# A change to a kernel

A Trainium2 kernel in raw Bass. Each change is traced through the code before it is run; then its result is given, and at the end why.

## The inputs

From the reference program:

~~~python
D_MODEL = 1024
BATCH = 1
SEQ = 512
DEPTH = 2
N_A_LAYERS = max(1, DEPTH // 2)
N_B_LAYERS = DEPTH - N_A_LAYERS
SSM_GROUP = 16
SSM_GROUPS = D_MODEL // SSM_GROUP
SSM_STATE = 64
STEP_MIN = 1e-3
STEP_MAX = 1e-1
N_HEADS = 16
QK_NOPE_DIM = 64
QK_ROPE_DIM = 32
QK_DIM = QK_NOPE_DIM + QK_ROPE_DIM
V_DIM = 64
Q_LORA_RANK = 384
KV_LORA_RANK = 256
ROPE_THETA = 10000.0
Q_BLOCK = 128
D_FF = -(-8 * D_MODEL // (3 * 256)) * 256
EPS = 1e-6
NEG_INF = -1e30
HEAD_DIM = 64
D_MIX = D_MODEL
HA = (D_MIX // 2) // (2 * HEAD_DIM)
HB = (D_MIX // 4) // HEAD_DIM
HC = (D_MIX // 4) // HEAD_DIM
WA = HA * 2 * HEAD_DIM
WB = HB * HEAD_DIM
WC = HC * HEAD_DIM
ROT_DIM = HEAD_DIM // 4
ROPE_THETA_2 = 500000.0
LN_EPS = 1e-5
SUBLN_EPS = 1e-5
DEEPNORM_ALPHA = (2 * DEPTH) ** 0.25
DEEPNORM_BETA = (8 * DEPTH) ** -0.25
SPLIT_SIZES = (WA, WA, WA, WA, WB, WB, WB, HB, WB, WC, WC, WC, WC)
VALUE_SEGMENTS = (2, 6, 11)
D_IN = sum(SPLIT_SIZES)
_drawn_inputs = setup_inputs
def setup_inputs(seed=0):
    out = dict(first_inputs(seed))
    for name, value in second_inputs(seed + 1).items():
        if name != "x":
            out[name + "_2"] = value
    return out
def setup_inputs(seed=0):
    import zlib
    import numpy as np
    out = dict(_drawn_inputs(seed))
    spreads = {}
    factors = {'mix_norm': 5.955,
     'ffn_norm': 2.876,
     'ssm_lambda_re': 8.0,
     'ssm_b_re': 3.227,
     'ssm_b_im': 3.226,
     'ssm_c_re': 3.194,
     'ssm_c_im': 3.221,
     'kv_in_norm': 8.0,
     'mla_kv_a_norm': 8.0,
     'mla_k_nope_norm': 8.0,
     'mla_k_rope_norm': 8.0,
     'mla_q_a_norm': 8.0,
     'mla_q_nope_norm': 8.0,
     'mla_q_rope_norm': 8.0,
     'ln_in_g_2': 2.726,
     'b_forget_2': 52.044,
     'lambda_q1_2': 2.934,
     'lambda_k1_2': 2.923,
     'lambda_q2_2': 8.0,
     'lambda_k2_2': 2.732,
     'subln_g_2': 8.0}
    for name, (base, spread) in spreads.items():
        noise = np.random.default_rng([zlib.crc32(name.encode()), seed]).standard_normal(out[name].shape)
        drawn = base * np.exp(spread * noise) if base else spread * noise
        out[name] = jnp.asarray(drawn.astype(out[name].dtype))
    for name, factor in factors.items():
        out[name] = (out[name] * factor).astype(out[name].dtype)
    return out
~~~

## The kernel

This version passes the check below. Parts that the changes do not touch are left out, as marked.

~~~python
import math
from contextlib import ExitStack
import numpy as np
import concourse.bass as bass
from concourse import mybir
F32 = mybir.dt.float32
F32R = mybir.dt.float32r
I32 = mybir.dt.int32
ACT = mybir.ActivationFunctionType
ALU = mybir.AluOpType
AX = mybir.AxisListType.X
P = 128
S = 512
D = 1024
KD = D // P
# ... lines 16 to 23 left out
NH, DN, DR, DV = 16, 64, 32, 64
KQ, KKV = 3, 2
# ... lines 26 to 54 left out
HEAD = 64
BLOCKS_B = [("q", 0), ("k", 0), ("v", 0), ("v", 1), ("q", 1), ("k", 1)]
for _p in range(1, NH // 2):
    BLOCKS_B += [("q", 2 * _p), ("q", 2 * _p + 1)] + [("k", _p + 1)] * (_p + 1 < NH // 2)
AT_B = {kind: n for n, kind in enumerate(BLOCKS_B)}
class Steps:
    def __init__(self, eng, sem):
        self.eng, self.sem, self.base, self.k = eng, sem, 0, 0
# ... lines 63 to 92 left out
        self.nc, self.base, self.size, self.at = nc, base, size, 0
# ... lines 94 to 101 left out
def build(nc, x_in, pos, vec, con, ssm_par, ssm_b, ssm_c, ssm_d, w_in, w_glu, w_gu0, w_dn0, w_a, w_q, w_k, w_v, w_o, w_gu1, w_dn1,
# ... lines 103 to 105 left out
    at = 0
# ... lines 107 to 115 left out
        st = Stage(name, at, turns, pattern, w, first)
# ... lines 117 to 120 left out
    tiles = {}
    n = 0
    for st in order:
        tiles[st.name] = n
# ... lines 125 to 132 left out
    xT = everywhere.tensor("xT", [P, KD, S])
# ... lines 134 to 143 left out
    acc = common.tensor("acc", [P, S])
    sd = common.tensor("sd", [P, S])
# ... lines 146 to 166 left out
    def column(name, k=0):
        return vecs[:, VEC[name] + k:VEC[name] + k + 1]
# ... lines 169 to 191 left out
    core = Region(nc, shared.base, 32 * KB)
# ... lines 193 to 221 left out
    ropeT = mla.tensor("ropeT", [P, S])
    pos_at = mla.base + mla.at
    posI = mla.tensor("posI", [P, S], I32)
    kst = [[mla.tensor(f"kst{p}{s}", [P, S]) for s in range(2)] for p in range(2)]
# ... lines 226 to 264 left out
    def out_bank(layer, n):
        return banks[(tiles[f"out{layer}"] + n) % 4 if n else 7][:, :]
    def exchanged(n):
        return sq[:, 1, :] if n % 2 else acc[:, :]
    def q_scale(slot):
        return -0.125 if slot < 6 else 1.0
    def value_bank(layer, half, j):
        return banks[4 + j if half else (tiles[f"out{layer}"] + j) % 4][:, :]
    def half_of(side):
        return slice(side * HEAD, (side + 1) * HEAD)
    lam_par = common.tensor("lam_par", [HEAD, 8])
    wbf = common.tensor("wbf", [P, 2, KD * 4])
# ... lines 277 to 282 stand in the diff
    def latent(n):
        return lat[:, n * S:(n + 1) * S]
    u_dram = nc.dram_tensor("u_dram", (NG, GK, CH, NCH), F32, kind="Internal").ap()
# ... lines 286 to 289 left out
    def x_square(k):
        return T[:, k, :] if k < 4 else (sq[:, 0, :], sq[:, 1, :], acc[:, :], sd[:, :])[k - 4]
# ... lines 292 to 299 left out
    with ExitStack() as ctx:
        sems = {}
        def sem(name):
            if name not in sems:
                sems[name] = ctx.enter_context(nc.semaphore(name))
            return sems[name]
        banks = [ctx.enter_context(nc.psum_tensor(f"bank{n}", [P, S], F32)) for n in range(8)]
        w_loaded = [sem(f"w_loaded{n}") for n in range(4)]
        w_high, w_split, w_used, evicted = sem("w_high"), sem("w_split"), sem("w_used"), sem("evicted")
# ... lines 309 to 312 left out
        def _(sp):
            def load(st, i, u):
                kts, k0 = st.pattern[u]
# ... lines 316 to 325 left out
                sp.dma_start(raw[:, slot, 0:kts * P], source[rows, col:col + kts * P]).then_inc(w_loaded[slot], 16)
# ... lines 327 to 392 left out
            for j in range(KD):
                sp.wait_ge(sem("ln_h"), 8 * 2 + j + 1)
                sp.dma_start(out[j * P:(j + 1) * P, :], xT[:, j, :]).then_inc(sem("out_written"), 16)
            sp.wait_ge(sem("out_written"), 16 * KD)
        @block.gpsimd
        def _(pool):
            step = Steps(pool, sem("pool_steps"))
            def make_v(q):
# ... lines 401 to 410 left out
                nc.gpsimd.tensor_tensor(v1, v1, t, ALU.subtract).then_inc(sem("v_ready"), 1)
# ... lines 412 to 465 left out
            for j in range(KD):
                pool.wait_ge(sem("x_perm"), j + 1)
                nc.gpsimd.tensor_copy(xT[:, j, :].rearrange("p (c m) -> p c m", m=CH),
                                      T[:, j % 4, :].rearrange("p (m c) -> p c m", m=CH)).then_inc(x_ready, 1)
# ... lines 470 to 477 stand in the diff
                    slot = n if n < 4 else n + 4
                    pool.wait_ge(evicted, tiles[f"qk{layer}"] + n + 5)
                    if n >= 2:
                        pool.wait_ge(sem("roped"), 8 * layer + n - 1)
# ... lines 482 to 487 stand in the diff
                pool.memset(ck_exact[:, :].bitcast(F32), 1.0).then_inc(sem("rows_one"), 1)
                pool.wait_ge(sem("rows_one"), 2 * layer + 2)
# ... lines 490 to 498 left out
                for p in range(2):
# ... lines 500 to 503 left out
                        add_later(side, 0, SOFF[2] + P, sp[:, side, SOFF[3]:SOFF[3] + P]).then_inc(sem("stick_later"), 1)
                    for side in range(2):
                        pool.wait_ge(sem("stick_soft"), 12 * layer + 6 * p + side + 3)
# ... lines 507 to 512 stand in the diff
                v = u + 2
                if v >= st.n:
                    v -= st.n
                    if not last:
                        i = i + 1
                    elif st.name in following:
                        st, i = following[st.name], 0
                    else:
                        return
                split_high(st, i, v)
            def split_high(st, i, u):
                b, kts = st.block(i, u), st.pattern[u][0]
                act.wait_ge(w_loaded[(st.base + u) % 4], st.landed(i, u))
                act.wait_ge(w_used, b + 1)
                nc.scalar.activation(wh[:, (st.base + u) % 2, 0:kts * P], raw[:, (st.base + u) % 4, 0:kts * P],
                                     ACT.Copy).then_inc(w_high, 1)
            step = Steps(act, sem("act_steps"))
            def output_high(pair):
                act.wait_ge(sem("pair_out"), pair + 1)
                nc.scalar.activation(kvH[:, pair, :], banks[6][:, :], ACT.Copy).then_inc(sem("ot_high"), 1)
            def prepare(n, k, gain, hi):
                act.wait_ge(x_ready, 8 * (n - 1) + k + 1)
                nc.scalar.activation(hi[:, k, :], xT[:, k, :], ACT.Identity, scale=column(gain, k)).then_inc(high_ready, 1)
                act.wait_ge(sem("sq_used"), 8 * n + k - 1)
                nc.scalar.activation(sq[:, k % 2, :], xT[:, k, :], ACT.Square).then_inc(sq_ready, 1)
            def deviation(n, scale, eps):
                nc.scalar.preload_act_table(ACT.Sqrt)
                act.wait_ge(stat_ready, n + 1)
                nc.scalar.activation(sd[:, :], banks[7][:, :], ACT.Sqrt, scale=scale, bias=tiny[:, eps:eps + 1]).then_inc(sd_ready, 1)
            def inverse_root(o, bank, scale, made, eps=0):
                step(nc.scalar.activation(o, bank, ACT.Ln, scale=scale, bias=tiny[0:o.shape[0], eps:eps + 1]))
                nc.scalar.activation(o, o, ACT.Exp, scale=-0.5).then_inc(made, 1)
# ... lines 545 to 547 left out
            nc.scalar.activation(sm[:, SM["step"], :], par[:, 2, :], ACT.Exp).then_inc(sem("factors_ready"), 1)
# ... lines 549 to 552 left out
            for k in range(KD):
                act.wait_ge(sem(f"x_loaded{k // 2}"), 16)
                nc.scalar.activation(xH[:, k, :], xT[:, k, :], ACT.Identity, scale=column("mix0", k)).then_inc(high_ready, 1)
                if k == 1:
                    act.wait_ge(sem("angle_ready"), 1)
# ... lines 558 to 561 left out
            def x_squares(ks):
                for k in ks:
                    nc.scalar.activation(x_square(k), xT[:, k, :], ACT.Square).then_inc(sq_ready, 1)
            def copy_w(q, hs):
                for h in hs:
# ... lines 567 to 569 left out
                    nc.scalar.activation(WM[:, h // 2, (h % 2) * 4:(h % 2) * 4 + 4, :].rearrange("p a b -> p (a b)"),
                                         banks[4 + h % 2][:, :], ACT.Copy).then_inc(sem("w_ready"), 1)
# ... lines 572 to 616 left out
            def turned_high(q):
                for t in range(2):
                    k = 2 * q + t
                    act.wait_ge(sem("z_turned"), k + 1)
                    nc.scalar.activation(zH[:, k, :], z_bank(t)[:, :], ACT.Copy).then_inc(sem("z_high"), 1)
# ... lines 622 to 655 left out
            def feed_forward(layer, n):
                deviation(n, 1.0 / D, 0)
                st = stages[f"gu{layer}"]
                def gate_up(i, last):
                    for u in range(st.n):
                        ahead(st, i, u, last)
                        if u % 2:
# ... lines 663 to 666 left out
                            nc.scalar.activation(hidH[:, bass.ds(2 * i + u // 2, 1), :].rearrange("p o n -> p (o n)"),
                                                 T[:, 3, :], ACT.Copy).then_inc(sem("hid_high"), 1)
                repeat(act, st.turns, gate_up)
            def ahead_only(name):
                st = stages[name]
                repeat(act, st.turns, lambda i, last: [ahead(st, i, u, last) for u in range(st.n)])
            def probs(H, s, j):
# ... lines 674 to 676 left out
                nc.scalar.activation(Pb[s][:, POFF[j]:POFF[j] + n], banks[j % 2][:, 0:n], ACT.Exp, scale=-1.0,
# ... lines 678 to 687 left out
            st = stages["a"]
            for k in range(KD):
                if k == KD // 2:
# ... lines 691 to 696 stand in the diff
                inverse_root(o[:, :], banks[5 + n][:, :], scale, sem("latroot_ready"))
            def latent_high(n):
# ... lines 699 to 726 stand in the diff
            def query_squares(h):
                u = AT_B["q", h]
                act.wait_ge(w_used, st.base + u + 3)
                nc.scalar.activation(T[:, 0, :], banks[2][:, :], ACT.Square).then_inc(sem("qsq_ready"), 1)
            def key_squares(pair):
                u = AT_B["k", pair]
                act.wait_ge(w_used, st.base + u + 3)
                nc.scalar.activation(T[:, 2, :], banks[3][:, :], ACT.Square).then_inc(sem("ksq_ready"), 1)
# ... lines 735 to 737 left out
            def key_root(pair):
                act.wait_ge(sem("kstat_ready"), pair + 1)
                inverse_root(acc[:, :], banks[7][:, :], 1.0, sem("rk_ready"))
            def store_values(m):
                half, j = m // 4, m % 4
                act.wait_ge(sem("v_made"), m + 1)
                nc.scalar.activation(Vm[:, j, half * S:(half + 1) * S], value_parts(m), ACT.Copy).then_inc(sem("v_got"), 1)
# ... lines 745 to 800 left out
            nc.scalar.activation(wbfH[:, :, :], wbf[:, :, :], ACT.Copy).then_inc(sem("small_ready"), 1)
# ... lines 802 to 809 left out
            def layer_norm(m, name, last=False):
                st = stages[name]
                blocks = 3 if name.startswith("dn") else 1
                nc.scalar.preload_act_table_set("natural_log_exp_and_others")
                def centred_square(n):
                    at = CENTRED.index(n)
                    act.wait_ge(sem("ln_centred"), 8 * m + at + 1)
                    if at >= 4:
                        act.wait_ge(sem("ln_sq_used"), 7 * m + at - 3)
                    nc.scalar.activation(squares[at % 4], xT[:, n, :], ACT.Square).then_inc(sem("ln_sq"), 1)
                for n in range(KD):
                    for b in range(blocks):
                        if n < KD - 1 or b < blocks - 1:
                            ahead(st, n // 4, n % 4 * blocks + b, n >= 4)
                    if n == 2:
                        act.wait_ge(sem("ln_part"), m + 1)
                        nc.scalar.activation(sd[:, :], banks[7][:, :], ACT.Copy, scale=1.0 / (2 * P)).then_inc(sem("ln_mean"), 1)
# ... lines 827 to 833 stand in the diff
                for k in range(KD):
                    act.wait_ge(sem("ln_scaled"), 8 * m + k + 1)
                    if last:
                        nc.scalar.activation(xT[:, k, :], xT[:, k, :], ACT.Identity, bias=column(shift, k)).then_inc(sem("ln_h"), 1)
                        continue
                    nc.scalar.activation(xH[:, k, :], xT[:, k, :], ACT.Identity, bias=column(shift, k)).then_inc(sem("ln_high"), 1)
                    if k == 4:
                        ahead(st, 1, 4 * blocks - 1, True)
            def evict(st, i, u, to, func=ACT.Copy):
                ahead(st, i, u, i == st.turns - 1)
                act.wait_ge(w_used, st.block(i, u) + 3)
                return nc.scalar.activation(to, banks[(tiles[st.name] + u) % 4][:, :], func)
            layer_norm(0, "dn1")
            for layer in range(2):
                st = stages[f"qk{layer}"]
                for n in range(8):
# ... lines 850 to 852 left out
                    nc.scalar.activation(qk[:, slot, :], banks[(tiles[st.name] + n) % 4][:, :], ACT.Copy, scale=q_scale(slot))\
                      .then_inc(evicted, 1)
# ... lines 855 to 881 left out
                def evict_mixed(u):
# ... lines 883 to 885 left out
                    nc.scalar.activation(to, banks[2 + u % 2 if u < 12 else 7][:, :], ACT.Copy,
                                         scale=q_scale(slot) if kind == "qk" else 1.0).then_inc(sem("mixed_evicted"), 1)
# ... lines 888 to 899 left out
                def pair_square(h):
# ... lines 901 to 903 left out
                    nc.scalar.activation(sq[:, h % 2, :], banks[6][:, :], ACT.Square).then_inc(sem("pair_square"), 1)
# ... lines 905 to 917 left out
                def gated_high(f):
                    act.wait_ge(sem("gated"), 8 * layer + f + 1)
                    nc.scalar.activation(gH[:, f, :], T[:, f % 4, :], ACT.Copy).then_inc(sem("gated_high"), 1)
# ... lines 921 to 989 left out
        def _(dve):
            step = Steps(dve, sem("dve_steps"))
            def ahead(st, i, u, last):
                v = u + 2
                if v >= st.n:
                    v -= st.n
                    if not last:
                        i = i + 1
                    elif st.name in following:
                        st, i = following[st.name], 0
                    else:
                        return
                split_low(st, i, v)
            def split_low(st, i, u):
                b, kts, s = st.block(i, u), st.pattern[u][0], (st.base + u) % 2
                dve.wait_ge(w_high, b + 1)
                nc.vector.tensor_tensor(wl[:, s, 0:kts * P], raw[:, (st.base + u) % 4, 0:kts * P],
                                        wh[:, s, 0:kts * P].bitcast(F32), ALU.subtract).then_inc(w_split, 1)
            def prepare(n, k, gain, hi, lo, made=None):
                dve.wait_ge(high_ready, (8 * n + k + 1) if made is None else made)
                nc.vector.scalar_tensor_tensor(lo[:, k, :], xT[:, k, :], column(gain, k), hi[:, k, :].bitcast(F32),
                                               ALU.mult, ALU.subtract).then_inc(h_ready, 1)
# ... lines 1012 to 1028 left out
            dve.sem_inc(evicted, 4)
# ... lines 1030 to 1046 left out
            def reduced(o, angle, phase, t):
                step(nc.vector.tensor_scalar(t, angle, phase, 1 / TWO_PI, ALU.add, ALU.mult))
                step(nc.vector.tensor_scalar(t, t, ROUND, ROUND, ALU.add, ALU.subtract))
                step(nc.vector.scalar_tensor_tensor(o, t, -PI_A, angle, ALU.mult, ALU.add))
                step(nc.vector.scalar_tensor_tensor(o, t, -PI_B, o, ALU.mult, ALU.add))
                step(nc.vector.scalar_tensor_tensor(o, t, -PI_C, o, ALU.mult, ALU.add))
                step(nc.vector.tensor_scalar(o, o, phase, PI_IN, ALU.add, ALU.min))
                return nc.vector.tensor_scalar(o, o, -PI_IN, None, ALU.max)
# ... lines 1055 to 1060 left out
            reduced(v("carg"), v("lis"), math.pi / 2, v("t")).then_inc(sem("angle_ready"), 1)
# ... lines 1062 to 1137 left out
            def x_low(k):
                dve.wait_ge(high_ready, k + 1)
                nc.vector.scalar_tensor_tensor(xL[:, k, :], xT[:, k, :], column("mix0", k), xH[:, k, :].bitcast(F32),
                                               ALU.mult, ALU.subtract).then_inc(h_ready, 1)
            def next_block(n):
                ahead(st, n // 4, n % 4, n >= 4)
            def take_input(j):
# ... lines 1145 to 1148 left out
                dve.sem_inc(evicted, 1)
# ... lines 1150 to 1183 left out
            def turned_low(q):
                for t in range(2):
                    k = 2 * q + t
                    dve.wait_ge(sem("z_high"), k + 1)
                    nc.vector.tensor_tensor(zL[:, k, :], z_bank(t)[:, :], zH[:, k, :].bitcast(F32), ALU.subtract).then_inc(h_ready, 1)
# ... lines 1189 to 1224 left out
            for i in range(st.turns):
                for u in range(st.n):
                    ahead(st, i, u, i == st.turns - 1)
                    if u % 2:
# ... lines 1229 to 1231 left out
                        dve.sem_inc(evicted, 2)
# ... lines 1233 to 1236 left out
            def feed_forward(layer, n):
                inverse(n)
                st = stages[f"gu{layer}"]
                def gate_up(i, last):
                    for u in range(st.n):
# ... lines 1242 to 1244 left out
                        if u % 2 == 0:
                            step(nc.vector.tensor_tensor(T[:, 0, :], bank(st, u), R[:, :], ALU.mult))
                            dve.sem_inc(evicted, 1)
# ... lines 1248 to 1250 left out
                        dve.sem_inc(evicted, 1)
# ... lines 1252 to 1262 left out
            for i in range(st.turns):
                for u in range(st.n):
                    ahead(st, i, u, i == st.turns - 1)
                    if u % 3 == 2:
# ... lines 1267 to 1270 left out
                        nc.vector.tensor_tensor(T[:, j % 4, :], bank(st, u // 3), xT[:, j, :], ALU.add).then_inc(sem("x_perm"), 1)
                        dve.wait_ge(sem("x_perm"), j + 1)
                        dve.sem_inc(evicted, 1)
# ... lines 1274 to 1299 left out
            for k in range(KD):
                if k == KD // 2:
                    ahead(st, 0, 0, True)
                dve.wait_ge(sem("kv_high"), k + 1)
# ... lines 1304 to 1309 stand in the diff
                    gain = column("q_a", n) if n < KQ else column("kv_a", n - KQ) if n < 5 else column("k_rope")
                    scale = qst[0] if n < KQ else qst[1] if n < 5 else root
# ... lines 1312 to 1338 stand in the diff
            top, bottom = slice(0, DN), slice(DN, P)
            scale = 1.0 / math.sqrt(DN + DR)
            dve.wait_ge(sem("rope_table"), 2)
            nc.vector.tensor_tensor(T[:, 3, :], latent(5), ropeT[:, :], ALU.mult).then_inc(sem("krope_part"), 1)
            ahead(st, 0, 1, True)
            dve.wait_ge(sem("krope_part"), 1)
            step(nc.vector.memset(ropeT[0:DN, :], 1.0))
            step(nc.vector.memset(qtab[1][DN:P, :], 1.0))
            for to, table, gain in ((qtab[0], ropeT, "q_even"), (qtab[1], qtab[1], "q_odd")):
                step(nc.vector.tensor_scalar(to[:, :], table[:, :], column(gain), -scale, ALU.mult, ALU.mult))
            dve.wait_ge(sem("krope_folded"), 1)
            def rope_rows(p):
                step(nc.vector.tensor_copy(kst[p][0][bottom, :], banks[6][bottom, :]))
                step(nc.vector.tensor_copy(kst[p][1][top, :], banks[6][top, :]))
# ... lines 1353 to 1383 left out
            def output_low(pair):
                dve.wait_ge(sem("ot_high"), pair + 1)
                nc.vector.tensor_tensor(kvL[:, pair, :], banks[6][:, :], kvH[:, pair, :].bitcast(F32), ALU.subtract).then_inc(h_ready, 1)
            for h in range(NH):
                pair, s = h // 2, h % 2
                if h:
# ... lines 1390 to 1395 stand in the diff
                take_sums(h, slice(3, 4))
                share_probs(h, 3)
                if pair and s:
                    output_low(pair - 1)
                if s == 0 and 1 <= pair < NH // 2 - 1:
                    head_keys(pair + 1)
                if h + 2 < NH:
                    head_queries(h + 2)
                if s and pair + 2 < NH // 2:
                    ahead(st, 0, AT_B["k", pair + 2], True)
                if h + 1 < NH:
                    row_least(h + 1, 2)
# ... lines 1408 to 1415 stand in the diff
                for j in range(KD):
                    for b in range(blocks):
                        ahead(st, j // 4, j % 4 * blocks + b, j >= 4)
                    dve.wait_ge(w_used, st.block(j // 4, j % 4 * blocks + blocks - 1) + 3)
                    step(nc.vector.tensor_tensor(xT[:, j, :], bank(st, j % 4), xT[:, j, :], ALU.add))
                    dve.sem_inc(evicted, 1)
                    dve.sem_inc(x_ready, 1)
                    after(j)
            output_low(NH // 2 - 1)
# ... lines 1425 to 1427 left out
            nc.vector.tensor_tensor(wbfL[:, :, :], wbf[:, :, :], wbfH[:, :, :].bitcast(F32), ALU.subtract).then_inc(sem("small_split"), 1)
            add_to_x("w_o", lambda j: prepare(3, j, "ffn1", xH, xL))
            dve.wait_ge(sem("small_ready"), 2)
            for layer in range(2):
                e = 8 + 2 * layer
                step(nc.vector.tensor_tensor(tiny[:, 20 + layer:21 + layer], tiny[:, e + 1:e + 2], tiny[:, e:e + 1], ALU.subtract))
                step(nc.vector.tensor_scalar(tiny[:, 20 + layer:21 + layer], tiny[:, 20 + layer:21 + layer], -LAM_INIT[layer], None, ALU.add))
                step(nc.vector.tensor_scalar(tiny[:, 22 + layer:23 + layer], column(f"subln{layer}"), 1.0 - LAM_INIT[layer], None, ALU.mult))
            feed_forward(1, 3)
            def layer_norm(m, name, bank_of, last=False):
                gain, shift = (("ln_in_g", "ln_g0", "ln_g1")[m], ("ln_in_b", "ln_b0", "ln_b1")[m])
                st = stages[name]
                blocks = 3 if name.startswith("dn") else 1
                def block_ahead(n, b):
                    ahead(st, n // 4, n % 4 * blocks + b, n >= 4)
                def centred(ins):
                    ins.then_inc(sem("ln_centred"), 1)
                    dve.wait_ge(sem("ln_centred"), 8 * m + CENTRED.index(made) + 1)
                def add_square(n):
                    at = CENTRED.index(n)
                    dve.wait_ge(sem("ln_sq"), 8 * m + at + 1)
# ... lines 1449 to 1453 left out
                    dve.wait_ge(sem("ln_sq_used"), 7 * m + at + 1)
                for n in range(KD):
# ... lines 1456 to 1476 left out
                    for b in range(blocks - 1):
                        block_ahead(n, b)
                    dve.wait_ge(w_used, st.block(n // 4, n % 4 * blocks + blocks - 1) + 3)
# ... lines 1480 to 1488 left out
                    dve.sem_inc(evicted, 1)
                    if n == 1:
                        step(nc.vector.tensor_tensor(acc[:, :], xT[:, 0, :], xT[:, 1, :], ALU.add))
                        dve.sem_inc(sem("ln_sum"), 1)
                    if n < KD - 1:
                        block_ahead(n, blocks - 1)
                def level(k):
# ... lines 1496 to 1527 stand in the diff
                dve.wait_ge(sem("ln_h"), 8 * m + 8)
            layer_norm(0, "dn1", lambda n: banks[(tiles["dn1"] + n) % 4][:, :])
            for layer in range(2):
                lam, sub_gain = tiny[:, 20 + layer:21 + layer], tiny[:, 22 + layer:23 + layer]
                st = stages[f"qk{layer}"]
                def rope(n):
# ... lines 1534 to 1537 left out
                    step(nc.vector.tensor_tensor(sd[:, :], exchanged(n), rope_sin, ALU.mult))
                    step(nc.vector.tensor_tensor(tile, tile, rope_cos, ALU.mult))
                    nc.vector.tensor_tensor(tile, tile, sd[:, :], ALU.add).then_inc(sem("roped"), 1)
# ... lines 1541 to 1606 left out
                def gated_low(f):
                    dve.wait_ge(sem("gated_high"), 8 * layer + f + 1)
                    nc.vector.tensor_tensor(gL[:, f, :], T[:, f % 4, :], gH[:, f, :].bitcast(F32), ALU.subtract).then_inc(h_ready, 1)
# ... lines 1610 to 1662 left out
        def _(pe):
            def product(st, i, u, hi, lo, bank, first=True, last=True, tile_ready=None, between=None):
                s, (kts, k0) = (st.base + u) % 2, st.pattern[u]
                pe.wait_ge(w_split, st.block(i, u) + 5)
                for kt in range(kts):
# ... lines 1668 to 1675 stand in the diff
                    ins = nc.tensor.matmul(bank, wl[:, s, w], hi[:, k, :], start=False, stop=last and kt == kts - 1)
                ins.then_inc(w_used, 1)
            def project(name, hi, lo, tile_ready=None, after_first=None):
                st = stages[name]
                def turn(i, first=False):
                    for u in range(st.n):
                        pe.wait_ge(evicted, tiles[name] + st.n * i + u + 1)
                        product(st, i, u, hi, lo, banks[(tiles[name] + u) % 4][:, :],
# ... lines 1684 to 1686 left out
                if tile_ready:
                    turn(0, first=True)
                    repeat(pe, st.turns - 1, lambda i, last: turn(i + 1))
                else:
                    repeat(pe, st.turns, lambda i, last: turn(i))
            def statistic(n):
                pe.wait_ge(acc_from, 8 * n + 8)
                nc.tensor.matmul(banks[7][:, :], const("ones"), acc[:, :], start=True, stop=True).then_inc(stat_ready, 1)
# ... lines 1695 to 1706 left out
            def lags(q):
# ... lines 1708 to 1712 left out
                if q == 1:
                    pe.wait_ge(evicted, KD + 3)
# ... lines 1715 to 1723 left out
            def states(q):
# ... lines 1725 to 1728 left out
                else:
                    pe.wait_ge(evicted, KD + 2)
# ... lines 1731 to 1738 left out
            def outputs(q):
                pe.wait_ge(h_ready, KD + 2 * q)
                if q == 0:
                    pe.wait_ge(evicted, KD + 4)
# ... lines 1743 to 1779 left out
            for n in range(KD):
                if n:
                    pe.wait_ge(evicted, (2, 3, 4, 6, 7, 7, 8)[n - 1])
# ... lines 1783 to 1825 left out
            for u in range(2, st.n):
                pe.wait_ge(evicted, tiles["w_glu"] + u + 1)
                product(st, 0, u, zH, zL, glu_bank(0, u))
            def glu_turn(i, last):
                for u in range(st.n):
                    pe.wait_ge(evicted, tiles["w_glu"] + st.n * (i + 1) + u + 1)
                    product(st, i + 1, u, zH, zL, glu_bank(1, u))
            repeat(pe, st.turns - 1, glu_turn)
            def part_mean(m):
                pe.wait_ge(sem("ln_sum"), 2 * m + 1)
                nc.tensor.matmul(banks[7][:, :], const("ones"), acc[:, :], start=True, stop=True).then_inc(sem("ln_part"), 1)
            def feed_forward(layer, n, h):
# ... lines 1838 to 1840 left out
                def turn(i, last):
                    for u in range(st.n):
                        kts, k0 = st.pattern[u]
                        pe.wait_ge(sem("hid_split"), KF * layer + k0 + kts)
                        tile = tiles[name] + u // 3
                        if u % 3 == 0:
                            pe.wait_ge(evicted, tiles[name] + 4 * i + u // 3 + 1)
# ... lines 1848 to 1890 left out
            def latent_mean(n):
                group = ((0, 1, 2), (3, 4), (5,))[n]
                pe.wait_ge(sem("latsq_ready"), group[-1] + 1)
                if n == 2:
                    pe.wait_ge(sd_ready, 3)
                    pe.wait_ge(sem("means_loaded"), 16)
                for m in group:
                    ins = nc.tensor.matmul(banks[5 + n][:, :], mean_of("mean_even") if n == 2 else const("ones"), latent_square(m),
                                           start=m == group[0], stop=m == group[-1])
                ins.then_inc(sem("latstat_ready"), 1)
            st = stages["a"]
            for u in range(6):
                if u == KQ:
                    pe.wait_ge(sem("kv_low"), KD)
# ... lines 1905 to 1916 stand in the diff
                product(st, 0, AT_B["q", h], cqH, cqL, banks[2][:, :])
            def pair_keys(pair):
                pe.wait_ge(sem("kv_used"), pair + 1)
                product(st, 0, AT_B["k", pair], cvH, cvL, banks[3][:, :])
            def query_mean(h):
                pe.wait_ge(sem("qsq_ready"), h + 1)
                if h:
                    pe.wait_ge(sem("rq_ready"), h)
                    pe.wait_ge(sem("rk_ready"), min(h // 2 + 1, NH // 2))
# ... lines 1926 to 1934 left out
            def values(m):
# ... lines 1936 to 1942 left out
                for kt in range(KKV):
# ... lines 1944 to 1946 left out
                    ins = nc.tensor.matmul(o, cvL[:, kt, rows], wh[:, b % 2, w], start=False, stop=kt == KKV - 1)
# ... lines 1948 to 1952 left out
            def output_part(u, ks):
                b = st_o.base + u
                if ks[0] == 0:
                    pe.wait_ge(sem("q_used"), NH + 1)
                    pe.wait_ge(sem("kv_used"), NH // 2 + 1)
                    pe.wait_ge(w_split, b + 5)
                o = banks[(tiles["w_o"] + u) % 4][:, :]
# ... lines 1960 to 1962 left out
                    nc.tensor.matmul(o, wh[:, b % 2, w], kvH[:, k, :], start=k == 0, stop=False)
                    nc.tensor.matmul(o, wh[:, b % 2, w], kvL[:, k, :], start=False, stop=False)
                    ins = nc.tensor.matmul(o, wl[:, b % 2, w], kvH[:, k, :], start=False, stop=k == KD - 1)
# ... lines 1966 to 1971 stand in the diff
            pair_keys(0)
            values(0)
            query_mean(0)
            values(1)
            key_mean(0)
# ... lines 1977 to 1982 stand in the diff
            values(5)
            scores(0, 0)
            values(6)
# ... lines 1986 to 1993 left out
            for h in range(NH):
                pair, s = h // 2, h % 2
                if h + 2 < NH:
                    head_queries(h + 2)
                if h == NH - 2:
# ... lines 1999 to 2021 left out
            for u in range(2, KD):
                pe.wait_ge(evicted, tiles["w_o"] + u + 1)
# ... lines 2024 to 2026 left out
            def layer_norm(m):
# ... lines 2028 to 2030 left out
                nc.tensor.matmul(banks[7][:, :], const("ones"), xT[:, KD - 1, :], start=False, stop=True).then_inc(sem("ln_delta"), 1)
                nc.tensor.matmul(banks[6][:, :], const("ones"), square_sum, start=True, stop=False)
                pe.wait_ge(sem("ln_sq"), 8 * m + 8)
                nc.tensor.matmul(banks[6][:, :], const("ones"), squares[3], start=False, stop=True).then_inc(sem("ln_stat"), 1)
            layer_norm(0)
            for layer in range(2):
                st = stages[f"qk{layer}"]
                for n in range(8):
                    pe.wait_ge(evicted, tiles[st.name] + n + 1)
# ... lines 2040 to 2059 left out
                for n in range(8):
                    half, s = n // 4, (st.base + n) % 2
                    pe.wait_ge(w_split, st.base + n + 5)
                    for kt in range(2):
                        k = n % 4 * 2 + kt
                        w = slice(kt * S, (kt + 1) * S)
                        for j in range(QT):
                            if k == 0 and half == 0:
                                pe.wait_ge(evicted, tiles[f"out{layer}"] + j + 1)
# ... lines 2069 to 2121 left out
                def weigh(m):
# ... lines 2123 to 2129 left out
                    for k in range(QT):
# ... lines 2131 to 2134 left out
                        for side in range(2):
                            at = S + (2 * (m - 4) + side) * HEAD
# ... lines 2137 to 2196 left out
                def stick_out(p):
                    pe.wait_ge(sem("stick_weights"), 12 * layer + 6 * p + 6)
                    pe.wait_ge(sem("gated"), 8 * layer + 6 + p)
                    for k in range(QT):
                        for side in range(2):
                            at = 768 + (2 * p + side) * HEAD
# ... lines 2203 to 2256 left out
                for u in range(2, KD):
                    pe.wait_ge(evicted, tiles[st.name] + u + 1)
# ... lines 2259 to 2380 left out
~~~

## The check

Each version is built for the chip and then run in the instruction-level simulator with its race detector on. The run must end, and the outputs must be finite and agree with the reference within bounds. A version can fail by a data race, a semaphore race, a deadlock, NaN or inf, wrong values, a read of memory that it has not written, or a refusal by the build. The simulator fills memory that was never written with NaN and refuses most reads of bytes that still belong to an earlier tile. The race detector takes semaphore waits and drains, with what follows from them, as order. Queue order serves between TensorE's matmuls and transposes, except in the row-tile case below; on another engine it does not order a compute instruction's write after an earlier compute instruction's read, whatever the distance. It also counts as data races, when nothing orders them, two engines on one PSUM bank and 32-partition quadrant, reads included; two matmuls from different row tiles of one tiling mode into one bank and quadrant; and two Pool instructions in which different Q7 cores both read or both write the same 16 partitions, the cores being counted from each operand's start partition. A wait on an engine's compute instruction covers its earlier compute instructions. Most reads of SBUF or PSUM bytes last written under another tensor's name are refused, padding included.

## Change 1, to the kernel above

~~~diff
--- before.py
+++ after.py
@@ -277,6 +277,7 @@
     wbfH = common.tensor("wbfH", [P, 2, KD * 4], F32R)
     wbfL = common.tensor("wbfL", [P, 2, KD * 4], F32R)
     CENTRED = (0, 1, 3, 2, 4, 5, 6, 7)
+    POOL_LEVELS = (4, 5, 6)
     square_sum = T[:, 0, :]
     squares = (sq[:, 0, :], sq[:, 1, :], T[:, 1, :], T[:, 2, :])
     lat = Oall[:, :, :].rearrange("p a b -> p (a b)")
@@ -470,8 +471,13 @@
             pool.wait_ge(sem("hid_used0"), 1)
             pool.dma_start(posI[:, :], pos.to_broadcast([P, S])).then_inc(sem("pos_loaded"), 16)
             pool.dma_start(means[:, :], con[:, CON["mean_even"][0]:CON["fold"][1]]).then_inc(sem("means_loaded"), 16)
+            def level(m):
+                pool.wait_ge(sem("ln_delta_copied"), m + 1)
+                pool.wait_ge(sem("ln_sq"), 8 * m + 8)
+                for k in POOL_LEVELS:
+                    nc.gpsimd.tensor_tensor(xT[:, k, :], xT[:, k, :], acc[:, :], ALU.subtract).then_inc(sem("ln_levelled"), 1)
             for layer in range(2):
-                pool.wait_ge(sem("ln_delta"), layer + 1)
+                level(layer)
                 for to, name in ((rope_cos, "cosA"), (rope_sin, "sinA")):
                     pool.dma_start(to, con[:, CON[name][0]:CON[name][1]]).then_inc(sem("rope_rows1"), 16)
                 for n in range(8):
@@ -482,6 +488,8 @@
                     elif n == 1:
                         pool.wait_ge(sem("rope_rows1"), 288 * layer + 32)
                     for at, source in ((0, 8), (8, 0), (HEAD, HEAD + 8), (HEAD + 8, HEAD)):
+                        if n == 0 and at == 0:
+                            pool.wait_ge(sem("ln_levelled"), 3 * layer + 3)
                         pool.dma_start(exchanged(n)[at:at + 8, :], qk[source:source + 8, slot, :]).then_inc(sem(f"rope_rows{n % 2}"), 16)
                 pool.wait_ge(sem("fg_ready"), layer + 1)
                 pool.memset(cq_exact[:, :].bitcast(F32), 1.0).then_inc(sem("rows_one"), 1)
@@ -507,6 +515,7 @@
                         pool.wait_ge(sem("stick_later"), 8 * layer + 4 * p + side + 1)
                         add_later(side, P, SOFF[1] + P, sp[:, side, SOFF[2]:SOFF[2] + P])
                         add_later(side, 2 * P, SOFF[1] + 2 * P, later[:, side, 0:P]).then_inc(sem("stick_later"), 1)
+            level(2)
         @block.scalar
         def _(act):
             def ahead(st, i, u, last):
@@ -691,6 +700,7 @@
                     ahead(st, 0, 0, True)
                 nc.scalar.activation(kvH[:, k, :], xT[:, k, :], ACT.Identity, scale=column("kvin", k)).then_inc(sem("kv_high"), 1)
             deviation(2, 1.0 / D, 0)
+            ahead(st, 0, 1, True)
             def latent_root(n):
                 o, scale = ((qst[0], 1.0 / (KQ * P)), (qst[1], 1.0 / (KKV * P)), (root, 1.0))[n]
                 act.wait_ge(sem("latstat_ready"), n + 1)
@@ -699,28 +709,29 @@
                 act.wait_ge(sem("latnorm_ready"), n + 1)
                 nc.scalar.activation(cqH[:, n, :] if n < KQ else cvH[:, n - KQ, :], latent(n), ACT.Copy).then_inc(sem("lat_high"), 1)
             def latent_turn(n):
-                if n:
-                    ahead(st, 0, n, True)
-                if n == KQ:
-                    latent_root(0)
                 act.wait_ge(sem("lat_ready"), n + 1)
                 nc.scalar.activation(latent_square(n), latent(n), ACT.Square).then_inc(sem("latsq_ready"), 1)
+            ahead(st, 0, 2, True)
             latent_turn(0)
+            ahead(st, 0, 3, True)
             latent_turn(1)
+            latent_turn(2)
             act.wait_ge(sem("angle_ready"), 2)
             nc.scalar.activation(ropeT[:, :], ropeT[:, :], ACT.Sin).then_inc(sem("rope_table"), 1)
             act.wait_ge(sem("rope_table"), 1)
             nc.scalar.activation(qtab[1][0:DN, :], ropeT[DN:P, :], ACT.Copy).then_inc(sem("rope_table"), 1)
             nc.scalar.preload_act_table_set("natural_log_exp_and_others")
-            latent_turn(2)
+            latent_root(0)
             latent_turn(3)
+            latent_turn(4)
             for n in range(KQ):
                 latent_high(n)
-            latent_turn(4)
+            ahead(st, 0, 4, True)
             latent_root(1)
             latent_high(KQ)
             latent_high(KQ + 1)
             latent_turn(5)
+            ahead(st, 0, 5, True)
             ahead(stages["b"], 0, 0, True)
             latent_root(2)
             st = stages["b"]
@@ -827,7 +838,9 @@
                     for k in {3: (0, 1, 3), 4: (2, 4), 5: (5,), 6: (6,), 7: (7,)}.get(n, ()):
                         centred_square(k)
                 act.wait_ge(sem("ln_delta"), m + 1)
-                nc.scalar.activation(sd[:, :], banks[7][:, :], ACT.Square, scale=1.0 / D).then_inc(sem("ln_delta_square"), 1)
+                nc.scalar.activation(acc[:, :], banks[7][:, :], ACT.Copy, scale=1.0 / D).then_inc(sem("ln_delta_copied"), 1)
+                act.wait_ge(sem("ln_delta_copied"), m + 1)
+                nc.scalar.activation(sd[:, :], acc[:, :], ACT.Square).then_inc(sem("ln_delta_square"), 1)
                 act.wait_ge(sem("ln_variance"), m + 1)
                 inverse_root(R[:, :], sd[:, :], 1.0, sem("ln_root"), eps=1)
                 shift = ("ln_in_b", "ln_b0", "ln_b1")[m]
@@ -1304,6 +1317,7 @@
                 nc.vector.scalar_tensor_tensor(kvL[:, k, :], xT[:, k, :], column("kvin", k), kvH[:, k, :].bitcast(F32),
                                                ALU.mult, ALU.subtract).then_inc(sem("kv_low"), 1)
             inverse(2)
+            ahead(st, 0, 1, True)
             def normalise(tiles_of):
                 for n in tiles_of:
                     dve.wait_ge(sem("latroot_ready"), 1 if n < KQ else 2 if n < 5 else 3)
@@ -1312,27 +1326,35 @@
                     nc.vector.scalar_tensor_tensor(latent(n), latent(n), gain, scale[:, :], ALU.mult, ALU.mult)\
                       .then_inc(sem("latnorm_ready"), 1)
                     dve.wait_ge(sem("latnorm_ready"), n + 1)
+            def latent_low(tiles_of):
                 for n in tiles_of:
                     if n < 5:
                         hi, lo = (cqH[:, n, :], cqL[:, n, :]) if n < KQ else (cvH[:, n - KQ, :], cvL[:, n - KQ, :])
                         dve.wait_ge(sem("lat_high"), n + 1)
                         nc.vector.tensor_tensor(lo, latent(n), hi.bitcast(F32), ALU.subtract).then_inc(sem("lat_split"), 1)
-            for n in range(6):
-                if n:
-                    ahead(st, 0, n, True)
+            def take_latent(n):
                 dve.wait_ge(w_used, st.block(0, n) + 3)
                 nc.vector.tensor_tensor(latent(n), bank(st, n), R[:, :], ALU.mult).then_inc(sem("lat_ready"), 1)
                 dve.wait_ge(sem("lat_ready"), n + 1)
                 dve.sem_inc(evicted, 1)
-                if n == 0:
-                    dve.wait_ge(sem("pos_loaded"), 16)
-                    step(nc.vector.tensor_copy(kst[0][0][:, :], posI[:, :]))
-                    step(nc.vector.tensor_scalar(kst[0][0][:, :], kst[0][0][:, :], column("inv_freq"), None, ALU.mult))
-                    reduced(ropeT[:, :], kst[0][0][:, :], column("phase"), kst[0][1][:, :]).then_inc(sem("angle_ready"), 1)
-                if n == KQ:
-                    normalise(range(KQ))
-                if n == KQ + 1:
-                    normalise(range(KQ, 5))
+            take_latent(0)
+            ahead(st, 0, 2, True)
+            dve.wait_ge(sem("pos_loaded"), 16)
+            step(nc.vector.tensor_copy(kst[0][0][:, :], posI[:, :]))
+            step(nc.vector.tensor_scalar(kst[0][0][:, :], kst[0][0][:, :], column("inv_freq"), None, ALU.mult))
+            reduced(ropeT[:, :], kst[0][0][:, :], column("phase"), kst[0][1][:, :]).then_inc(sem("angle_ready"), 1)
+            take_latent(1)
+            take_latent(2)
+            ahead(st, 0, 3, True)
+            take_latent(3)
+            take_latent(4)
+            normalise(range(KQ))
+            latent_low(range(KQ))
+            ahead(st, 0, 4, True)
+            normalise(range(KQ, 5))
+            take_latent(5)
+            latent_low(range(KQ, 5))
+            ahead(st, 0, 5, True)
             st = stages["b"]
             ahead(st, 0, 0, True)
             normalise(range(5, 6))
@@ -1390,6 +1412,8 @@
                     share_first(h)
                 if h + 2 < NH - 2:
                     ahead(st, 0, AT_B["q", h + 2], True)
+                elif NH - 2 <= h + 1 < NH:
+                    ahead(st, 0, AT_B["q", h + 1], True)
                 if h + 1 < NH:
                     row_least(h + 1, 0)
                     row_least(h + 1, 1)
@@ -1408,8 +1432,6 @@
                 copy_turned(h)
                 if h + 1 < NH:
                     row_least(h + 1, 3)
-                if NH - 2 <= h + 2 < NH:
-                    ahead(st, 0, AT_B["q", h + 2], True)
             def add_to_x(name, after):
                 st = stages[name]
                 blocks = 3 if name.startswith("dn") else 1
@@ -1496,32 +1518,35 @@
                     nc.vector.scalar_tensor_tensor(xT[:, k, :], banks[7][:, :], -1.0 / D, xT[:, k, :], ALU.mult, ALU.add)\
                       .then_inc(sem("ln_level"), 1)
                 def scale(k):
-                    dve.wait_ge(sem("ln_level"), 8 * m + k + 1)
+                    if k in POOL_LEVELS:
+                        dve.wait_ge(sem("ln_levelled"), 3 * m + POOL_LEVELS.index(k) + 1)
+                    else:
+                        dve.wait_ge(sem("ln_level"), 5 * m + min(k, 4) + 1)
                     nc.vector.scalar_tensor_tensor(xT[:, k, :], xT[:, k, :], column(gain, k), R[:, :], ALU.mult, ALU.mult)\
                       .then_inc(sem("ln_scaled"), 1)
                 def low(k):
                     dve.wait_ge(sem("ln_high"), 8 * m + k + 1)
                     nc.vector.scalar_tensor_tensor(xL[:, k, :], xT[:, k, :], column(shift, k), xH[:, k, :].bitcast(F32),
                                                    ALU.add, ALU.subtract).then_inc(h_ready, 1)
-                dve.wait_ge(sem("ln_delta_square"), m + 1)
+                dve.wait_ge(sem("ln_delta_copied"), m + 1)
                 level(0)
                 level(1)
                 dve.wait_ge(sem("ln_stat"), m + 1)
+                dve.wait_ge(sem("ln_delta_square"), m + 1)
                 nc.vector.scalar_tensor_tensor(sd[:, :], banks[6][:, :], 1.0 / D, sd[:, :], ALU.mult, ALU.subtract).then_inc(sem("ln_variance"), 1)
                 level(2)
                 level(3)
                 dve.wait_ge(sem("ln_root"), m + 1)
                 for k in range(KD):
                     scale(k)
-                    if k + 4 < KD:
-                        level(k + 4)
                     if k and not last:
                         low(k - 1)
-                    if k == 5 and not last:
-                        block_ahead(KD - 1, blocks - 1)
+                    if k == 3:
+                        level(KD - 1)
                 if last:
                     return
                 low(KD - 1)
+                block_ahead(KD - 1, blocks - 1)
                 dve.wait_ge(h_ready, 56 + 16 * m)
                 for k in range(KD):
                     nc.vector.tensor_scalar(xT[:, k, :], xT[:, k, :], column(shift, k), None, ALU.add).then_inc(sem("ln_h"), 1)
@@ -1668,8 +1693,8 @@
                     k = kt + (k0 if st.name.startswith("dn") else 0)
                     if tile_ready:
                         pe.wait_ge(h_ready, tile_ready + kt)
-                    if between and kt == kts // 2:
-                        between()
+                    if between and kt == between[0]:
+                        between[1]()
                     w = slice(kt * P, (kt + 1) * P)
                     nc.tensor.matmul(bank, wh[:, s, w], hi[:, k, :], start=first and kt == 0, stop=False)
                     nc.tensor.matmul(bank, wh[:, s, w], lo[:, k, :], start=False, stop=False)
@@ -1905,12 +1930,9 @@
                 pe.wait_ge(evicted, tiles["a"] + u + 1)
                 hi, lo = (xH, xL) if u < KQ else (kvH, kvL)
                 product(st, 0, u, hi, lo, banks[(tiles["a"] + u) % 4][:, :], tile_ready=25 if u == 0 else None,
-                        between=(lambda: latent_mean(1)) if u == 5 else None)
+                        between={4: (6, lambda: latent_mean(0)), 5: (4, lambda: latent_mean(1))}.get(u))
                 if u == 0:
                     statistic(2)
-                if u == KQ:
-                    latent_mean(0)
-            pe.wait_ge(evicted, tiles["b"] + 4)
             st = stages["b"]
             def head_queries(h):
                 pe.wait_ge(sem("q_used"), h + 1)
@@ -1966,6 +1988,7 @@
                 if ks[-1] == KD - 1:
                     ins.then_inc(w_used, 1)
             pe.wait_ge(sem("lat_split"), KQ)
+            pe.wait_ge(evicted, tiles["b"] + 2)
             head_queries(0)
             latent_mean(2)
             pe.wait_ge(sem("lat_split"), KQ + KKV)
@@ -1977,6 +2000,7 @@
             pe.wait_ge(sem("krope_part"), 1)
             pe.wait_ge(sem("latroot_ready"), 2)
             nc.tensor.matmul(banks[6][:, :], mean_of("fold"), T[:, 3, :], start=True, stop=True).then_inc(sem("krope_folded"), 1)
+            pe.wait_ge(evicted, tiles["b"] + 4)
             values(2)
             values(3)
             values(4)
~~~

### Trace

1. Inventory, in diff order.
 - `POOL_LEVELS = (4, 5, 6)`: a constant.
 - Pool `level(m)`: reads `acc` and `xT[4..6]`, writes `xT[4..6]`, increments `ln_levelled`. It replaces the `ln_delta` wait and is called for m = 0, 1, 2.
 - Pool rope: a wait on `ln_levelled` before the first DMA into `exchanged(0)` = `acc`.
 - ScalarE, stage "a": the `ahead`, `latent_turn` and `latent_root` calls are reordered.
 - ScalarE norm: bank 7 is copied to `acc` (`ln_delta_copied`), then squared into `sd`.
 - VectorE, stage "a": `take_latent`, `normalise` and `latent_low` are split and reordered.
 - VectorE heads: two `ahead` calls move.
 - VectorE norm: five levels instead of eight, new waits, `block_ahead` later.
 - TensorE: `between` becomes a pair, `latent_mean(0)` moves into product 4, and the `evicted` wait `tiles["b"] + 4` is split into +2 and +4.

2. Who holds `acc` when ScalarE writes it? The printed earlier uses are the VectorE sum (`ln_sum`) and the TensorE read in `part_mean` (`ln_part`). TensorE issues `ln_delta` after that read, and ScalarE waits `ln_delta, m + 1`. Matmuls complete in program order by the Trainium skill's TensorE page, so the write follows the reads. `sd` held the mean. Its VectorE readers produce the centred tiles, the last of which feeds the `xT[:, KD - 1, :]` matmul that raises `ln_delta`.

3. Is the ScalarE square a same-engine read after write with nothing between? `act.wait_ge(sem("ln_delta_copied"), m + 1)` stands between them, and each m adds exactly one.

4. Does bank 7 get two readers at once? ScalarE now reads it only in the copy. VectorE's first `level(0)` waits `ln_delta_copied`, so the copy has completed, and the square reads `acc`, not the bank. The PSUM page counts read against read as a collision; here the two reads are ordered. `level(7)` runs at k = 3, as `level(k + 4)` did before.

5. Pool operands: out, in0 and in1 are all SBUF fp32 from partition 0, so each core stays on its own 16 partitions. PSUM is not touched, which is why the copy exists. `xT[4..6]` were read by ScalarE squares: `ln_sq >= 8m + 8` covers them. VectorE's writes precede the squares that read them. The write is ordered on all of these.

6. Counts. `ln_level` for m = 0 comes from levels 0, 1, 2, 3, 7, giving 1 to 5. Scale waits `5m + min(k, 4) + 1`: k = 0 needs 1, k = 3 needs 4, k = 7 needs 5. For m = 2, k = 7 needs 15 = 3 × 5. `ln_levelled`: k = 4, 5, 6 need 3m + 1, 2, 3, up to 9 at m = 2, which `level(2)` supplies. Everything agrees.

7. Is `acc` overwritten while Pool or ScalarE reads it? The next writer is the `exchanged(0)` DMA, behind `ln_levelled >= 3 * layer + 3`. ScalarE's square is behind `evicted >= tiles + 5`, since ScalarE's qk evictions follow the norm. `exchanged(1)` is `sq[:, 1, :]` and is not affected. The table DMAs only start later than before.

8. Variance: VectorE overwrites `sd` after `ln_stat` and also `ln_delta_square`, so the removed first wait reappears before its real use. `ln_delta_copied` comes later on ScalarE than every `centred_square` and covers the squares' reads of `xT`.

9. Could Pool stall the norm? `level(1)` queues behind layer 0's Pool work, which precedes the next norm anyway. `block_ahead(KD - 1, ...)` after `low(7)` needs ScalarE's split issued at k = 4, which waits on its weight load (`w_loaded`) and on the previous stage's products. The next stage's block 0 was split earlier. No cycle appears.

10. Stage "a", forward run. Block u + 2 needs product u. Products 0 to 2 need blocks 0, 1 (earlier) and 2 (`ahead(st, 0, 0)`). `ahead(0, 1)` needs product 1, which needs no latent evicted. VectorE does `take_latent(0)`, then `ahead(0, 2)`, matching ScalarE's high split after product 2. ScalarE's `ahead(0, 3)` needs product 3, whose block 3 came from `ahead(0, 1)`.

11. Does `latent_mean(0)` inside product 4 lock up? At kt = 6 of 8 it waits `latsq_ready >= 3`, from `latent_turn(2)`, which needs `take_latent(2)`, that is product 2, and stands behind ScalarE's `ahead(0, 3)`, that is product 3. Product 4 starts on `take_latent(0)` and block 4, both available. `take_latent(4)` then follows product 4, and `normalise(range(KQ))` gets `latroot_ready` 1 from `latent_root(0)`. ScalarE's turns 3 and 4 need `lat_ready` 4 and 5, raised before VectorE's `normalise`. No loop.

12. Product 5 needs `take_latent(1)`, block 5 and, at kt = 4, `latsq_ready >= 5` from turn 4. `latent_root(1)` follows, then `normalise(3, 4)`, `take_latent(5)` and `latent_low(3, 4)`, whose `lat_high` 4 and 5 ScalarE gives before `latent_turn(5)`. `ahead(0, 4)` and `ahead(0, 5)` prepare b's blocks 0 and 1 after products 4 and 5 on both engines.

13. Latent overwrites: `normalise(0..2)` writes tiles already squared (`latroot_ready` 1 follows turns 0 to 2). Turns 3 and 4 still come after `latent_root(0)`, and turn 5 after `latent_root(1)`, so any reuse of the `latent_square` buffers keeps those two orders; their definition is left out. Turn 2 now precedes the Sin, but `lat_ready` 3 comes after `reduced`, so the scratch there is finished.

14. The lowered wait. `head_queries(0)` writes bank 2 after `lat_split >= 3` and `evicted >= tiles["b"] + 2`. With six "a" tiles and the initial four credits, +2 means tiles 0 to 3 evicted; `lat_split` 3 also follows `take_latent(4)`. Is tile 5 in bank 2? D_FF is 2816; likely counts 8 + 16 + 44 + 8 = 76 put "a" at banks 0, 1, 2, 3, 0, 1, so tile 5 is in bank 1. The exact tile list is left out. For `pair_keys` and `values(0)`, `lat_split >= 5` comes from `latent_low(3, 4)`, after `take_latent(5)`: all six tiles are out, whatever bank is chosen.

15. Heads. The `ahead` for q14 and q15 (blocks 24, 25 of 26) splits w_o blocks 0 and 1, at h = 13 and h = 14 instead of the ends of 12 and 13. Block order holds: q13 and k7 at h = 11, nothing at 12. TensorE's `output_part` waits for them. Its call sites are left out; the visible special case starts at `h == NH - 2`, when block 0 (h = 13) is already done. Block 1 comes after `share_first(14)`, which needs head 14's scores, and `row_least(h + 1, 3)` shows these wanted in iteration 13. A lock would need an early unseen call for block 1.

16. Forecast. No failure is found. The riskiest new access is Pool's read of `acc` against the DMA into `exchanged(0)`, closed by `pool.wait_ge(sem("ln_levelled"), 3 * layer + 3)`. The remaining risk is the unseen `output_part` placement and the unseen bank map. The version is expected to pass.

Verdict before the run: it passes the check (chance of passing: 81 in 100).

### Result

The version passed the check. It also gave the right result on a Trainium2 chip.

## Why change 1 passed

A near version failed with a data race:

~~~text
PsumBankConflict: PSUM bank conflict (core 0): DVE READ(bank7) and the earlier Activation READ(bank7) both use PSUM bank 7, partitions 0-31, and nothing orders them: the earlier instruction is Activation instruction #666 and engine DVE is only synchronized with Activation instructions through #665.
Prior Instruction I-2722 : ACT Activation out=[dt.float32@acc_59_set:[[512, 128], [1, 512]]] in=[dt.float32@bank7_set:[[512, 128], [1, 512]], 0, 0.0009765625, 0] func=ActivationFunctionType.Copy  update:S[ln_delta_square]++1
[cut]
~~~

From that version to this one:

~~~diff
--- before.py
+++ after.py
@@ -473,5 +473,5 @@
             pool.dma_start(means[:, :], con[:, CON["mean_even"][0]:CON["fold"][1]]).then_inc(sem("means_loaded"), 16)
             def level(m):
-                pool.wait_ge(sem("ln_delta_square"), 2 * m + 2)
+                pool.wait_ge(sem("ln_delta_copied"), m + 1)
                 pool.wait_ge(sem("ln_sq"), 8 * m + 8)
                 for k in POOL_LEVELS:
@@ -839,6 +839,7 @@
                         centred_square(k)
                 act.wait_ge(sem("ln_delta"), m + 1)
-                nc.scalar.activation(sd[:, :], banks[7][:, :], ACT.Square, scale=1.0 / D).then_inc(sem("ln_delta_square"), 1)
-                nc.scalar.activation(acc[:, :], banks[7][:, :], ACT.Copy, scale=1.0 / D).then_inc(sem("ln_delta_square"), 1)
+                nc.scalar.activation(acc[:, :], banks[7][:, :], ACT.Copy, scale=1.0 / D).then_inc(sem("ln_delta_copied"), 1)
+                act.wait_ge(sem("ln_delta_copied"), m + 1)
+                nc.scalar.activation(sd[:, :], acc[:, :], ACT.Square).then_inc(sem("ln_delta_square"), 1)
                 act.wait_ge(sem("ln_variance"), m + 1)
                 inverse_root(R[:, :], sd[:, :], 1.0, sem("ln_root"), eps=1)
@@ -1528,8 +1529,9 @@
                     nc.vector.scalar_tensor_tensor(xL[:, k, :], xT[:, k, :], column(shift, k), xH[:, k, :].bitcast(F32),
                                                    ALU.add, ALU.subtract).then_inc(h_ready, 1)
-                dve.wait_ge(sem("ln_delta_square"), 2 * m + 1)
+                dve.wait_ge(sem("ln_delta_copied"), m + 1)
                 level(0)
                 level(1)
                 dve.wait_ge(sem("ln_stat"), m + 1)
+                dve.wait_ge(sem("ln_delta_square"), m + 1)
                 nc.vector.scalar_tensor_tensor(sd[:, :], banks[6][:, :], 1.0 / D, sd[:, :], ALU.mult, ALU.subtract).then_inc(sem("ln_variance"), 1)
                 level(2)
~~~

The weakest place is bank 7 once `ln_delta` has landed: ScalarE reads it to fill `acc`, and VectorE's `level(0)` and `level(1)` read it too. The PSUM page counts two engines reading one bank and quadrant together as a collision, and the checker counts reads as well.

The near version had two ScalarE readers of the bank: a Square into `sd`, then a Copy into `acc`, each raising `ln_delta_square`. VectorE waited for `2 * m + 1`, which only the Square supplies. The message names that Copy (out `acc`, scale 0.0009765625 = 1/1024, updating `ln_delta_square`) as Activation instruction #666, with DVE synchronized only through #665, likely the Square. The DVE read is likely in `level(0)`; the message does not name it.

Here the Copy is the only ScalarE instruction in the printed norm tail that reads bank 7 after `ln_delta`. It alone raises `ln_delta_copied`, once per norm, and `dve.wait_ge(sem("ln_delta_copied"), m + 1)` stands before `level(0)`. The Square now reads `acc`, behind ScalarE's own wait on that count. VectorE's in-place rewrite of `sd` keeps its guard through the later `ln_delta_square` wait. Pool reads `acc` behind `ln_delta_copied`, without PSUM.

The trace in hindsight. The forecast was right. Step 4 decided it: one ScalarE reader of bank 7, ordered before `level(0)`; the near version's message shows exactly that hazard. Recounted: `ln_level` reaches 15 and `ln_levelled` 9 at m = 2; `BLOCKS_B` has 26 entries with q14 and q15 at 24 and 25; `tiles["b"] + 2` means four "a" tiles evicted. Step 16 ranked Pool's read of `acc` as riskiest, while the near run broke at bank 7, which step 4 had closed. Step 13 leaned on the unprinted `latent_square`, step 14 on guessed tile counts, step 15 on unprinted `output_part` calls; the pass settles those doubts for this version, and the chip run gave the right result.

To carry over. When a change adds a second read of a PSUM bank on one engine, check that the other engine's wait is met only once the last of those reads has completed, since two engines' reads of one bank and quadrant also collide when nothing orders them.
